# A change to a kernel

A Trainium2 kernel in raw Bass for eight cores. Each change is traced through the code before it is run; then its result is given, and at the end why.

## The reference

~~~python
import jax, jax.numpy as jnp
from jax import lax
import numpy as np
D_MODEL = 2048
BATCH = 8
SEQ = 2048
DEPTH = 4
CHUNK = 64
QBLK = 128
EPS = 1e-6
A_HEADS = 8
A_NOPE = 128
A_ROPE = 64
A_VDIM = 128
A_QLORA = 512
A_KVLORA = 256
ROPE_THETA = 10000.0
B_HEADS = 8
B_HDIM = 128
B_PREV = 8
B_BAND = (B_PREV + 1) * CHUNK
REL_CLIP = 128
SG_WIDTH = D_MODEL
SG_GROUPS = 8
SG_LEN = 128
A_WIDTH = A_HEADS * A_VDIM
B_WIDTH = B_HEADS * B_HDIM
AB_WIDTH = A_WIDTH + B_WIDTH
AB_IN = A_QLORA + A_KVLORA + A_ROPE + 3 * B_WIDTH + AB_WIDTH
N_EVEN = (DEPTH + 1) // 2
N_ODD = DEPTH // 2
kernel_name = "hybrid_mla_bandattn_gmlp_sandwich_adaln"
def rmsnorm(x, g):
    xf = x.astype(jnp.float32)
    y = xf * lax.rsqrt(jnp.mean(xf * xf, axis=-1, keepdims=True) + EPS)
    return y.astype(x.dtype) * g
def layernorm(x, g, b):
    xf = x.astype(jnp.float32)
    mu = jnp.mean(xf, axis=-1, keepdims=True)
    var = jnp.mean(jnp.square(xf - mu), axis=-1, keepdims=True)
    return ((xf - mu) * lax.rsqrt(var + EPS)).astype(x.dtype) * g + b
def rope(x, pos):
    half = x.shape[-1] // 2
    freqs = ROPE_THETA ** (-jnp.arange(half, dtype=jnp.float32) / half)
    ang = pos[:, None] * freqs[None, :]
    cos = jnp.cos(ang)[:, None, :].astype(x.dtype)
    sin = jnp.sin(ang)[:, None, :].astype(x.dtype)
    x1, x2 = x[..., :half], x[..., half:]
    return jnp.concatenate([x1 * cos - x2 * sin, x1 * sin + x2 * cos], axis=-1)
def chunk_causal_attention(q, k, v):
    bsz, s_len, h, dk = q.shape
    nb = s_len // QBLK
    scale = dk ** -0.5
    qb = q.reshape(bsz, nb, QBLK, h, dk).swapaxes(0, 1)
    kchunk = jnp.arange(s_len) // CHUNK
    def one(args):
        qi, i = args
        s = jnp.einsum('bqhd,bkhd->bhqk', qi, k, preferred_element_type=jnp.float32) * scale
        qchunk = (i * QBLK + jnp.arange(QBLK)) // CHUNK
        mask = kchunk[None, :] <= qchunk[:, None]
        p = jax.nn.softmax(jnp.where(mask, s, -jnp.inf), axis=-1)
        return jnp.einsum('bhqk,bkhd->bqhd', p.astype(v.dtype), v)
    o = lax.map(one, (qb, jnp.arange(nb)))
    return o.swapaxes(0, 1).reshape(bsz, s_len, h, v.shape[-1])
def chunk_band_attention(q, k, v, rel_table):
    bsz, s_len, h, d = q.shape
    nc = s_len // CHUNK
    scale = d ** -0.5
    pad = ((0, 0), (B_PREV * CHUNK, 0), (0, 0), (0, 0))
    kp = jnp.pad(k, pad)
    vp = jnp.pad(v, pad)
    rel = (B_PREV * CHUNK + jnp.arange(CHUNK))[:, None] - jnp.arange(B_BAND)[None, :]
    bias = rel_table[:, jnp.clip(rel, -REL_CLIP, REL_CLIP) + REL_CLIP].astype(jnp.float32)
    def one(i):
        qi = lax.dynamic_slice_in_dim(q, i * CHUNK, CHUNK, axis=1)
        kb = lax.dynamic_slice_in_dim(kp, i * CHUNK, B_BAND, axis=1)
        vb = lax.dynamic_slice_in_dim(vp, i * CHUNK, B_BAND, axis=1)
        s = jnp.einsum('bqhd,bkhd->bhqk', qi, kb, preferred_element_type=jnp.float32) * scale + bias[None]
        valid = (i - B_PREV) * CHUNK + jnp.arange(B_BAND) >= 0
        p = jax.nn.softmax(jnp.where(valid[None, None, None, :], s, -jnp.inf), axis=-1)
        return jnp.einsum('bhqk,bkhd->bqhd', p.astype(vb.dtype), vb)
    o = lax.map(one, jnp.arange(nc))
    return o.swapaxes(0, 1).reshape(bsz, s_len, h, d)
def mla_band_mixer(h, w_in, g_q, w_uq, g_kv, w_ukv, rel_table, w_out, pos):
    bsz, s_len, _ = h.shape
    z = h @ w_in
    o1 = A_QLORA
    o2 = o1 + A_KVLORA
    o3 = o2 + A_ROPE
    o4 = o3 + B_WIDTH
    o5 = o4 + B_WIDTH
    o6 = o5 + B_WIDTH
    cq, ckv, kr, bq, bk, bv, gate = jnp.split(z, [o1, o2, o3, o4, o5, o6], axis=-1)
    q = (rmsnorm(cq, g_q) @ w_uq).reshape(bsz, s_len, A_HEADS, A_NOPE + A_ROPE)
    q = jnp.concatenate([q[..., :A_NOPE], rope(q[..., A_NOPE:], pos)], axis=-1)
    kv = (rmsnorm(ckv, g_kv) @ w_ukv).reshape(bsz, s_len, A_HEADS, A_NOPE + A_VDIM)
    kr = rope(kr[:, :, None, :], pos)
    k = jnp.concatenate([kv[..., :A_NOPE], jnp.broadcast_to(kr, (bsz, s_len, A_HEADS, A_ROPE))], axis=-1)
    oa = chunk_causal_attention(q, k, kv[..., A_NOPE:]).reshape(bsz, s_len, A_WIDTH)
    shp = (bsz, s_len, B_HEADS, B_HDIM)
    ob = chunk_band_attention(bq.reshape(shp), bk.reshape(shp), bv.reshape(shp), rel_table)
    ob = ob.reshape(bsz, s_len, B_WIDTH)
    y = jnp.concatenate([oa, ob], axis=-1) * jax.nn.silu(gate)
    return y @ w_out
def spatial_gating_mixer(h, w_in, ln_g, ln_b, w_s, b_s, w_out):
    bsz, s_len, _ = h.shape
    u, v, gate = jnp.split(h @ w_in, 3, axis=-1)
    v = layernorm(v, ln_g, ln_b)
    n = s_len // SG_LEN
    dg = SG_WIDTH // SG_GROUPS
    v = v.reshape(bsz, n, SG_LEN, SG_GROUPS, dg)
    cpos = jnp.arange(SG_LEN) // CHUNK
    mask = cpos[None, :] <= cpos[:, None]
    ws = jnp.where(mask[None], w_s, jnp.zeros((), w_s.dtype))
    sv = jnp.einsum('gij,bnjgd->bnigd', ws, v) + b_s.T[:, :, None]
    y = u * sv.reshape(bsz, s_len, SG_WIDTH) * jax.nn.silu(gate)
    return y @ w_out
def setup_inputs(seed: int = 0) -> dict:
    key = jax.random.key(seed)
    ks = jax.random.split(key, 20)
    f32 = jnp.float32
    nrm = lambda k, shp, s: jax.random.normal(k, shp, f32) * s
    return {
        "x": nrm(ks[0], (BATCH, SEQ, D_MODEL), 1.0),
        "c": nrm(ks[1], (BATCH, D_MODEL), 1.0),
        "w_mod": nrm(ks[2], (DEPTH, D_MODEL, 3 * D_MODEL), 0.5 * D_MODEL ** -0.5),
        "b_mod": nrm(ks[3], (DEPTH, 3 * D_MODEL), 0.01),
        "g_pre": 1.0 + nrm(ks[4], (DEPTH, D_MODEL), 0.05),
        "g_post": 1.0 + nrm(ks[5], (DEPTH, D_MODEL), 0.05),
        "ab_w_in": nrm(ks[6], (N_EVEN, D_MODEL, AB_IN), D_MODEL ** -0.5),
        "a_g_q": 1.0 + nrm(ks[7], (N_EVEN, A_QLORA), 0.05),
        "a_w_uq": nrm(ks[8], (N_EVEN, A_QLORA, A_HEADS * (A_NOPE + A_ROPE)), A_QLORA ** -0.5),
        "a_g_kv": 1.0 + nrm(ks[9], (N_EVEN, A_KVLORA), 0.05),
        "a_w_ukv": nrm(ks[10], (N_EVEN, A_KVLORA, A_HEADS * (A_NOPE + A_VDIM)), A_KVLORA ** -0.5),
        "b_rel_bias": nrm(ks[11], (N_EVEN, B_HEADS, 2 * REL_CLIP + 1), 0.5),
        "ab_w_out": nrm(ks[12], (N_EVEN, AB_WIDTH, D_MODEL), AB_WIDTH ** -0.5),
        "sg_w_in": nrm(ks[13], (N_ODD, D_MODEL, 3 * SG_WIDTH), D_MODEL ** -0.5),
        "sg_ln_g": 1.0 + nrm(ks[14], (N_ODD, SG_WIDTH), 0.05),
        "sg_ln_b": nrm(ks[15], (N_ODD, SG_WIDTH), 0.01),
        "sg_w_s": nrm(ks[16], (N_ODD, SG_GROUPS, SG_LEN, SG_LEN), 0.5 * SG_LEN ** -0.5),
        "sg_b_s": 1.0 + nrm(ks[17], (N_ODD, SG_GROUPS, SG_LEN), 0.05),
        "sg_w_out": nrm(ks[18], (N_ODD, SG_WIDTH, D_MODEL), SG_WIDTH ** -0.5),
    }
def reference(x, c, w_mod, b_mod, g_pre, g_post, ab_w_in, a_g_q, a_w_uq, a_g_kv, a_w_ukv,
              b_rel_bias, ab_w_out, sg_w_in, sg_ln_g, sg_ln_b, sg_w_s, sg_b_s, sg_w_out):
    pos = jnp.arange(x.shape[1], dtype=jnp.float32)
    cs = jax.nn.silu(c)
    for l in range(DEPTH):
        mod = cs @ w_mod[l] + b_mod[l]
        shift, scale, gate = jnp.split(mod[:, None, :], 3, axis=-1)
        h = rmsnorm(x, g_pre[l]) * (1 + scale) + shift
        i = l // 2
        if l % 2 == 0:
            y = mla_band_mixer(h, ab_w_in[i], a_g_q[i], a_w_uq[i], a_g_kv[i], a_w_ukv[i],
                               b_rel_bias[i], ab_w_out[i], pos)
        else:
            y = spatial_gating_mixer(h, sg_w_in[i], sg_ln_g[i], sg_ln_b[i], sg_w_s[i],
                                     sg_b_s[i], sg_w_out[i])
        x = x + gate * rmsnorm(y, g_post[l])
    return x
~~~

## The kernel

This version passes the check below. Parts that the changes do not touch are left out, as marked.

~~~python
import numpy as np
from contextlib import ExitStack
import concourse.bass as bass
import concourse.mybir as mybir
from concourse.bass_utils import run_bass_kernel_spmd
F32 = mybir.dt.float32
BF16 = mybir.dt.bfloat16
AF = mybir.ActivationFunctionType
ALU = mybir.AluOpType
AX = mybir.AxisListType
S = 2048
D = 2048
# ... lines 13 to 29 left out
        self.at = 0
        self.hold = 0
def _merge(d, s):
    for k, v in s.items():
        if d.get(k, 0) < v:
            d[k] = v
class Prog:
    NS = 8
    def __init__(self, nc, es):
# ... lines 39 to 42 left out
        self.dq = ("sp", "pool", "act")
        self.dsem = {q: [es.enter_context(nc.semaphore("d_%s%d" % (q, i))) for i in range(self.NS)] for q in self.dq}
        self.reset()
    def reset(self):
# ... lines 47 to 49 left out
        self.stream = {e: [] for e in ("pe", "act", "dve", "pool", "sp")}
# ... lines 51 to 76 left out
    def op(self, eng, fn, r=(), w=(), wp=(), sig=True, dma=False, wl=False):
# ... lines 78 to 85 left out
        if eng != "pe":
            xs = [t for t in (*r, *w, *wp) if t.psum]
            if xs:
# ... lines 89 to 91 left out
                for t in xs:
                    for d_ in (t.w, t.r, t.pr):
                        for k, v in d_.items():
# ... lines 95 to 102 left out
        for t in (*r, *w, *wp):
            for e2, ps in self.pendset.items():
# ... lines 105 to 115 left out
        if eng == "pe":
            waits.pop("pe", None)
        elif xs:
# ... lines 119 to 130 left out
            else:
                waits.pop(eng, None)
        if dma:
# ... lines 134 to 142 left out
        else:
            pr, pw, pwp = self.pend[eng]
            pr.extend(r)
            pw.extend(w)
            pwp.extend(wp)
            if sig:
# ... lines 149 to 162 left out
    def emit(self, eng, e):
        seen = {}
        for waits, fn, inc in self.stream[eng]:
            for k, v in waits.items():
# ... lines 167 to 176 left out
def build(depth=DEPTH, stop=None):
# ... lines 178 to 180 left out
        return nc.dram_tensor(name, list(shape), dt, kind="ExternalInput").ap()
# ... lines 182 to 185 left out
    w_mod = din("w_mod", [4, D, 6144])
# ... lines 187 to 208 left out
    MROW = dscr("MROW", [12, D], F32)
# ... lines 210 to 220 left out
    with es:
        def sb(name, shape, dt):
            return es.enter_context(nc.sbuf_tensor(name, list(shape), dt))
        A = sb("A", [128, 16 * 2048], BF16)
        A3 = A[:].rearrange("p (k t) -> p k t", t=2048)
        AR = sb("AR", [128, 142 * 512], BF16)
        WB = [AR[:, 8192 * i:8192 * (i + 1)] for i in range(4)]
        SL = [AR[:, 32768 + 4096 * i:32768 + 4096 * (i + 1)] for i in range(8)]
        HB = [AR[:, 65536 + 2048 * i:65536 + 2048 * (i + 1)] for i in range(2)]
        row = AR[0:1, 69632:70656].bitcast(F32)
        brow = AR[0:1, 70656:71680].bitcast(F32)
        grow = AR[0:1, 71680:72704].bitcast(F32)
        PS = es.enter_context(nc.psum_tensor("PS", [128, 4096], F32))
        identb = sb("identb", [128, 128], BF16)
# ... lines 235 to 240 stand in the diff
        lnb_t = AR[:, 69632 + 288:69632 + 320].bitcast(F32)
        st = sb("st", [128, 60], F32)
        P = Prog(nc, es)
        A_t = [[Tok("A%d_%d" % (k, t)) for t in range(16)] for k in range(16)]
        WB_t = [Tok("WB%d" % i) for i in range(4)]
        H_t = [Tok("H%d" % i) for i in range(16)]
        HB_t = [Tok("HB%d" % i) for i in range(2)]
        PS_t = [Tok("PS%d" % i, psum=True) for i in range(8)]
        c_t = Tok("consts")
        st_t = [Tok("st%d" % i) for i in range(5)]
        row_t = Tok("row")
        brow_t = Tok("brow")
        grow_t = Tok("grow")
        M_t = [Tok("M%d" % i) for i in range(12)]
# ... lines 255 to 268 left out
        def H32(i):
            return H(i).bitcast(F32)
# ... lines 271 to 274 left out
        def bank(b):
            return PS[:, b * 512:(b + 1) * 512]
        def Ag(k, g):
            return A_t[k][4 * g:4 * g + 4]
        def mm(o, lhsT, rhs, start, stop, r, w, sig):
            P.op("pe", lambda e: e.matmul(o, lhsT, rhs, start=start, stop=stop), r=r, w=w, sig=sig)
        def act(o, i, func, r, w=(), wp=(), bias=None, scale=None, accum=None):
            kw = {}
            if bias is not None:
                kw["bias"] = bias
            if scale is not None:
                kw["scale"] = scale
            if accum is not None:
                kw["accum_out"] = accum
            P.op("act", lambda e: e.activation(out=o, in_=i, func=func, **kw), r=r, w=w, wp=wp)
        def ts(eng, o, i, s1, s2, op0, op1, r, w=(), wp=()):
            if s2 is None:
                P.op(eng, lambda e: e.tensor_scalar(o, i, s1, None, op0), r=r, w=w, wp=wp)
            else:
                P.op(eng, lambda e: e.tensor_scalar(o, i, s1, s2, op0, op1), r=r, w=w, wp=wp)
        def stt(eng, o, i0, sc, i1, op0, op1, r, w=(), wp=()):
            P.op(eng, lambda e: e.scalar_tensor_tensor(o, i0, sc, i1, op0, op1), r=r, w=w, wp=wp)
        def tt(eng, o, i0, i1, op, r, w=(), wp=()):
            P.op(eng, lambda e: e.tensor_tensor(o, i0, i1, op), r=r, w=w, wp=wp)
# ... lines 299 to 304 left out
        def dma(q, o, i, r=(), w=(), wp=(), slow=False):
            if slow:
                P.op(q, lambda e: e.dma_start(out=o, in_=i, allow_slow_non_contiguous=True), r=r, w=w, wp=wp, dma=True)
            else:
                P.op(q, lambda e: e.dma_start(out=o, in_=i), r=r, w=w, wp=wp, dma=True)
# ... lines 310 to 312 left out
        rr = {"bank": 0, "fm": 0, "w": 0, "st": 0, "b6": 0, "mod": 0}
        def nb():
            b = rr["bank"] % 8
            rr["bank"] += 1
            return b
        def nfm():
            b = 4 * (rr["fm"] % 2)
            rr["fm"] += 1
# ... lines 321 to 323 left out
        WBUF["V2"] = (AR[:, 32768:40960], [H_t[k] for k in range(0, 4)])
        WBUF["V3"] = (AR[:, 40960:49152], [H_t[k] for k in range(4, 8)])
        def wpump(force=-1):
            while plan["issued"] < len(plan["fns"]):
# ... lines 328 to 332 left out
        def wload_generic(buf, issue_fn):
            k = plan["k"]
            plan["k"] += 1
            if P.hook is None:
                plan["fns"].append(issue_fn)
                plan["ready"].append(max(t.at for t in WBUF[buf][1]))
                issue_fn()
            elif plan["issued"] <= k:
                wpump(k)
        def ring():
            rr["w"] += 1
            return "W%d" % ((rr["w"] - 1) % 4)
        def wload(src, nkc, ncols, bufcols=None, col_off=0, buf=None):
            bufcols = bufcols or ncols
            buf = buf or ring()
            ap, toks = WBUF[buf]
            view = ap[:, 0:nkc * bufcols].rearrange("p (k c) -> p k c", c=bufcols)
            def issue():
                P.op("pool", lambda e: e.dma_start(out=view[:, :, col_off:col_off + ncols], in_=src.rearrange("(k p) c -> p k c", p=128)),
                     w=toks, dma=True, wl=True)
            wload_generic(buf, issue)
            return view, toks
        def consts():
            dma("pool", identb[:], ident_d[:, :], w=[c_t])
            mset("dve", onesb[:], 1.0, wp=[c_t])
            mset("dve", onesf[:], 1.0, wp=[c_t])
# ... lines 359 to 364 stand in the diff
                return
            l, cg = mod_seq[n]
            c0 = (cg % 4) * 512
            dma("sp", brow, b_mod[l:l + 1, cg * 512:(cg + 1) * 512], w=[brow_t])
            if cg // 4 == 1:
                dma("sp", grow, g_pre[l:l + 1, c0:c0 + 512], w=[grow_t])
            elif cg // 4 == 2:
                dma("sp", grow, g_post[l:l + 1, c0:c0 + 512], w=[grow_t])
        def mod_group(l, cg, b=None):
            n = rr["mod"]
            assert mod_seq[n] == (l, cg)
            rr["mod"] += 1
# ... lines 377 to 396 stand in the diff
                t.hold += 1
            def go():
                for t in toks:
                    t.hold -= 1
                fn()
            return go
# ... lines 403 to 410 left out
        def b6():
            rr["b6"] += 1
            return (rr["b6"] - 1) % 6
# ... lines 414 to 417 left out
        def rep_load(j, m):
            dma("sp", Fs(j), MROW[m:m + 1, :].broadcast_to([128, D]), r=[M_t[m]], w=F_t(j))
        def norm_stages(l_out, l_next, Xprev, Xnext):
# ... lines 421 to 426 left out
            def load(t_):
                dma("sp", Fs(xs(t_)), Xprev[t_ * 128:(t_ + 1) * 128, :], r=[X_t[id(Xprev)][t_]], w=F_t(xs(t_)))
            def newst(t_):
                si = rr["st"] % 5
                rr["st"] += 1
                cols[t_] = (si, si * 12)
            def s1(t_):
# ... lines 434 to 436 left out
                P.op("dve", lambda e: e.tensor_reduce(st[:, c + 4:c + 5], st[:, c:c + 4], AX.X, ALU.add), r=s_, w=s_)
                act(st[:, c + 5:c + 6], st[:, c + 4:c + 5], AF.Sqrt, r=s_, w=s_, bias=EPS, scale=1.0 / D)
                recip(st[:, c + 6:c + 7], st[:, c + 5:c + 6], r=s_, w=s_)
                stt("dve", x, y, st[:, c + 6:c + 7], x, ALU.mult, ALU.add, r=F_t(ys(t_)) + F_t(xs(t_)) + s_, w=F_t(xs(t_)))
                dma("sp", Xnext[t_ * 128:(t_ + 1) * 128, :], x, r=F_t(xs(t_)), w=[X_t[id(Xnext)][t_]])
            def s2(t_):
# ... lines 443 to 449 left out
                stt("dve", y, x, st[:, c + 9:c + 10], Fs(AR_), ALU.mult, ALU.mult, r=F_t(xs(t_)) + F_t(AR_) + s_, w=F_t(ys(t_)))
                tt("pool", h, y, Fs(BR_), ALU.add, r=F_t(ys(t_)) + F_t(BR_), w=[ht])
                ht.hold += 1
            def s3(t_):
                h, ht = HB[t_ % 2], HB_t[t_ % 2]
                ht.hold -= 1
                for q in range(2):
                    b = 6 + q
                    tp = bank(b).bitcast(BF16)
                    for j in range(8):
                        fc = 8 * q + j
                        o, i_ = tp[:, j * 128:(j + 1) * 128], h[:, fc * 128:(fc + 1) * 128]
                        P.op("pe", lambda e, o=o, i_=i_: e.transpose(o, i_, identb[:]), r=[ht, c_t], w=[PS_t[b]], sig=(j == 7))
# ... lines 463 to 483 left out
        def out_norm(l, w_out_l, Xprev, Xnext, make_h, bufs):
            load, newst, s1, s2, s3, cols, hold2 = norm_stages(l, l + 1, Xprev, Xnext)
            ws = []
            for cg in range(4):
                ws.append(wload(w_out_l[:, cg * 512:(cg + 1) * 512], 16, 512, buf=bufs[cg]))
# ... lines 489 to 502 left out
            for u, (t_, cg) in enumerate(units):
                wv, wt = ws[cg]
                if cg == 0:
                    newst(t_)
                b = b6()
                for kc in range(16):
                    mm(bank(b), A3[:, kc, t_ * 128:(t_ + 1) * 128], wv[:, kc, :], kc == 0, kc == 15,
                       r=[A_t[kc][t_]] + wt, w=[PS_t[b]], sig=(kc == 15))
                si, c = cols[t_]
                j = 1 + t_ % 2
                tt("dve", Fs(j)[:, cg * 512:(cg + 1) * 512], bank(b), Fs(0)[:, cg * 512:(cg + 1) * 512], ALU.mult,
# ... lines 514 to 527 left out
                for fn in tasks.pop(u, []):
# ... lines 529 to 532 left out
        def fm_unit(wv, wt, cols, nkc, rhs_fn, b, tg, M=128):
            for kc in range(nkc):
                rhs, rt = rhs_fn(kc, tg)
                mm(bank(b)[0:M, :], wv[:, kc, cols], rhs, kc == 0, kc == nkc - 1, r=wt + rt, w=[PS_t[b]], sig=(kc == nkc - 1))
            tick()
        def fm_block(wv, wt, cols, nkc, rhs_fn, b0, M=128, banks=None):
            for kc in range(nkc):
                for tg in range(4):
                    rhs, rt = rhs_fn(kc, tg)
                    b = b0 + tg
                    mm(bank(b)[0:M, :], wv[:, kc, cols], rhs, kc == 0, kc == nkc - 1, r=wt + rt, w=[PS_t[b]], sig=(kc == nkc - 1))
        def rhs_A(kc, tg):
            return A3[:, kc, tg * 512:(tg + 1) * 512], Ag(kc, tg)
        def tm_tile(t_, rhs_fn, nkc, lhs_fn):
            b = nb()
            for kc in range(nkc):
                lhsT, lt = lhs_fn(kc, t_)
                rhs, rt = rhs_fn(kc)
                mm(bank(b), lhsT, rhs, kc == 0, kc == nkc - 1, r=lt + rt, w=[PS_t[b]], sig=(kc == nkc - 1))
            return b
        def lhs_A(kc, t_):
            return A3[:, kc, t_ * 128:(t_ + 1) * 128], [A_t[kc][t_]]
# ... lines 555 to 563 left out
        def rope_tm(src, srct, ngr, t_, ta, tb, dst, rtok, wtok):
            cs_ = H32(0)[:, t_ * 64:t_ * 64 + 64]
# ... lines 566 to 568 left out
            tt("dve", ta.rearrange("p (g c) -> p g c", c=32), v3, c_b, ALU.mult, r=srct + [H_t[0]], w=[rtok])
            tt("dve", tb.rearrange("p (g c) -> p g c", c=32), v3, s_b, ALU.mult, r=srct + [H_t[0]], wp=[rtok])
            ta4, tb4_, d4 = [z.rearrange("p (g h c) -> p g h c", h=2, c=32) for z in (ta, tb, dst)]
            tt("dve", d4[:, :, 0, :], ta4[:, :, 0, :], tb4_[:, :, 1, :], ALU.subtract, r=[rtok], w=[wtok])
            tt("dve", d4[:, :, 1, :], ta4[:, :, 1, :], tb4_[:, :, 0, :], ALU.add, r=[rtok], wp=[wtok])
        def even_layer(i, mods, pre):
            w_in = ab_w_in[i]
            tok_split(H_t[1], LRN_t[0:3])
            dma("sp", H32(0), ropecs[:, :], w=[H_t[0]])
            gq_r, gkv_r = H32(1)[:, 0:512], H32(1)[:, 512:768]
            ta_s, tb_s = H32(1)[:, 768:832], H32(1)[:, 832:896]
            dma("sp", gq_r, a_g_q[i:i + 1, :].broadcast_to([128, 512]), w=[LRN_t[0]])
            dma("sp", gkv_r, a_g_kv[i:i + 1, :].broadcast_to([128, 256]), wp=[LRN_t[0]])
            tok_split(row_t, LRN_t[3:6])
            wv, wt = wload(w_in[:, 0:512], 16, 512)
            bb_ = WBUF["W%d" % (rr["w"] % 4)]
            tok_split(bb_[1][0], LRN_t[6:9])
            wv1, wt1 = wload(w_in[:, 512:832], 16, 320)
# ... lines 587 to 596 left out
            def lr_stats(t_, bc, bk):
                cq_s, ckv_s, KT, T3 = sets[t_ % 2]
                sc = H32(1)[:, 896 + 8 * (t_ % 2):904 + 8 * (t_ % 2)]
# ... lines 600 to 604 left out
                stt("dve", cq_s, bank(bc), sc[:, 4:5], gq_r, ALU.mult, ALU.mult, r=[PS_t[bc], LRN_t[0]] + tk, w=[T3[0]])
                stt("dve", ckv_s, bank(bk)[:, 0:256], sc[:, 5:6], gkv_r, ALU.mult, ALU.mult, r=[PS_t[bk], LRN_t[0]] + tk, w=[T3[1]])
                rope_tm(bank(bk)[:, 256:320], [PS_t[bk]], 1, t_, ta_s, tb_s, KT[:, 64:128], RT_t[0], T3[2])
            def lr_trans(t_):
# ... lines 609 to 614 left out
                for j, (i_, tk) in enumerate(srcs):
                    o = tp[:, j * 128:(j + 1) * 128]
                    P.op("pe", lambda e, o=o, i_=i_: e.transpose(o, i_, identb[:]), r=[tk, c_t], w=[PS_t[b]], sig=(j == 7))
# ... lines 618 to 626 left out
            for t_ in range(16):
                if pre is not None:
                    pre(t_ + 3)
                bc = b6()
                for kc in range(16):
                    mm(bank(bc), A3[:, kc, t_ * 128:(t_ + 1) * 128], wv[:, kc, :], kc == 0, kc == 15,
                       r=[A_t[kc][t_]] + wt, w=[PS_t[bc]], sig=(kc == 15))
# ... lines 634 to 636 left out
                bk = b6()
                for kc in range(16):
                    mm(bank(bk)[:, 0:320], A3[:, kc, t_ * 128:(t_ + 1) * 128], wv1[:, kc, :], kc == 0, kc == 15,
                       r=[A_t[kc][t_]] + wt1, w=[PS_t[bk]], sig=(kc == 15))
# ... lines 641 to 645 left out
            tok_join(row_t, LRN_t[3:6])
            tok_join(bb_[1][0], [bb_[1][0]] + LRN_t[6:9])
            bb_[1][0].at = P.nops + 1
            for k in range(2):
                dma("sp", KRz[k][0], ck_ap[:, 4096 + 2048 * k:6144 + 2048 * k], r=ck_tk, w=[KRz[k][1]])
            wkv, wkt = wload(a_w_ukv[i], 2, 2048)
# ... lines 652 to 655 left out
            def wq_issue():
                P.op("pool", lambda e: e.dma_start(out=WBUF[bq_][0][:, 0:6144].rearrange("p (k c) -> p k c", c=1536), in_=a_w_uq[i].rearrange("(k p) c -> p k c", p=128)),
                     w=wqt, dma=True, wl=True)
            wload_generic(bq_, wq_issue)
            def rhs_ckv(kc, tg):
                return ckvn[kc][:, tg * 512:(tg + 1) * 512], ck_tk
            eh = [12, 13, 14, 15]
            ek = 0
            for h in range(8):
# ... lines 665 to 670 left out
                dma("sp", KN[h], H(hi), r=[H_t[hi]], w=[KN_t[h]])
            for t_ in range(16):
                hi = eh[ek % 4]
                ek += 1
                for half in range(2):
                    b = tm_tile(t_, lambda kc: (wkv4[:, kc, 4 * half:4 * half + 4, 128:256], wkt), 2,
                                lambda kc, t2: (ckvn[kc][:, t2 * 128:(t2 + 1) * 128], ck_tk))
                    evac_copy(H(hi)[:, half * 512:half * 512 + 512], bank(b), r=[PS_t[b]], wp=[H_t[hi]])
                dma("sp", VA[t_ * 128:(t_ + 1) * 128, :], H(hi)[:, 0:1024], r=[H_t[hi]], wp=[VA_t])
# ... lines 680 to 682 left out
            def qr_trans():
                t_ = qr_p.pop(0)
                QT = H(3)[:, 512 * (t_ % 2):512 * (t_ % 2) + 512]
                b = nb()
                tp = bank(b).bitcast(BF16)
                for j in range(4):
                    o, i_ = tp[:, j * 128:(j + 1) * 128], QT[:, j * 128:(j + 1) * 128]
                    P.op("pe", lambda e, o=o, i_=i_: e.transpose(o, i_, identb[:]), r=[RT_t[2 + t_ % 2], c_t], w=[PS_t[b]], sig=(j == 3))
# ... lines 691 to 694 left out
                if t_ % 4 == 3:
                    tg = t_ // 4
                    dma("sp", QR[:, :, tg * 512:(tg + 1) * 512].rearrange("j p t -> p j t"), sv, r=[H_t[hs]], wp=QR_t)
            def qr_unit(t_):
                b = nb()
                for kc in range(4):
                    mm(bank(b), cqn[kc][:, t_ * 128:(t_ + 1) * 128], wq4[:, kc, :, 128:192], kc == 0, kc == 3,
                       r=wqt + cq_tk, w=[PS_t[b]], sig=(kc == 3))
                rope_tm(bank(b), [PS_t[b]], 8, t_, H32(2)[:, 0:512], H32(2)[:, 512:1024], H(3)[:, 512 * (t_ % 2):512 * (t_ % 2) + 512],
                        H_t[2], RT_t[2 + t_ % 2])
                qr_p.append(t_)
            for h in range(8):
                hi = eh[ek % 4]
                ek += 1
                for tg in range(4):
                    b = nb()
                    for kc in range(4):
                        mm(bank(b), wq4[:, kc, h, 0:128], cqn[kc][:, tg * 512:(tg + 1) * 512], kc == 0, kc == 3,
                           r=wqt + cq_tk, w=[PS_t[b]], sig=(kc == 3))
                    act(H(hi)[:, tg * 512:(tg + 1) * 512], bank(b), AF.Copy, r=[PS_t[b]], wp=[H_t[hi]])
                    if tg % 2 == 0:
                        qr_unit(2 * h + tg // 2)
                    elif len(qr_p) > 1:
                        qr_trans()
                dma("sp", QN[h], H(hi), r=[H_t[hi]], w=[QN_t[h]])
            qr_trans()
# ... lines 721 to 732 stand in the diff
                        wv_, wt_ = slab(c0 + blk * 128)
                    b0 = nfm()
                    fm_block(wv_, wt_, slice((blk % 4) * 128, (blk % 4) * 128 + 128), 16, rhs_A, b0)
                    o, ot = stage(4 * (blk % 2), 4)
# ... lines 737 to 742 stand in the diff
                    b = tm_tile(t_, lambda kc: (wv_[:, kc, :], wt_), 16, lhs_A)
# ... lines 744 to 749 stand in the diff
            for cg in range(2):
                tm_cols(2880 + cg * 512, evac_copy, BV[:, cg * 512:(cg + 1) * 512], BV_t)
            early(1)
            for cg in (0, 2, 1, 3):
# ... lines 754 to 763 stand in the diff
            for ch in children:
                ch.w = dict(parent.w)
                ch.r = dict(parent.r)
                ch.pr = dict(parent.pr)
                ch.closed = parent.closed
        def tok_join(parent, children):
# ... lines 770 to 779 left out
        PTB_t = [Tok("PTB%d" % k) for k in range(4)]
        TP_t = [Tok("TP%d" % k) for k in range(4)]
        def a_items(n):
            out_ = []
            for G in range(8):
                tiles = [(kt, 0, 256) for kt in range(2 * G)] + [(2 * G, 0, 256), (2 * G + 1, 128, 128)]
                its = []
                for k in range(0, len(tiles), 2):
                    its.append([(kt, c0, N, 256 * j) for j, (kt, c0, N) in enumerate(tiles[k:k + 2])])
                for k, tl in enumerate(its):
                    masks = [(64, off) for kt, c0, N, off in tl if kt >= 2 * G]
                    out_.append(("a", n, G, k == 0, k == len(its) - 1, tl, masks, False))
            return out_
        def b_items(n):
            out_ = []
            for G in range(8):
# ... lines 796 to 798 left out
                elif G > 1:
# ... lines 800 to 806 left out
        def attn(i, KRz):
# ... lines 808 to 834 left out
            tok_split(H_t[14], TP_t + PTB_t[0:2])
            tok_split(H_t[15], bt_t + PTB_t[2:4])
# ... lines 837 to 840 left out
            PTB = [H(14 + k // 2)[:, 1024 + 512 * (k % 2):1536 + 512 * (k % 2)] for k in range(4)]
            TP = [H(14)[:, k * 256:(k + 1) * 256] for k in range(4)]
            bt = [H32(15)[:, k * 256:(k + 1) * 256] for k in range(2)]
# ... lines 844 to 852 left out
            def load_kv(kind, n):
# ... lines 854 to 857 left out
                dma("sp", k_, kd[n], r=[kdt[n]], w=[kt_])
                dma("sp", v_[:, :, 0:128], vd[:, n * 128:(n + 1) * 128].rearrange("(t p) d -> p t d", p=128), r=[vdt], w=[vt_])
                if kind == "b":
                    dma("sp", bt[n % 2], tb4[i, n], w=[bt_t[n % 2]])
# ... lines 862 to 864 left out
            def load_set(kind, m, parts="qrg"):
# ... lines 866 to 871 left out
                if "q" in parts:
                    dma("sp", slots[cq], (QN if kind == "a" else BQ)[n][:, gs], r=[QN_t[n] if kind == "a" else BQ_t[n]], w=[SS_t[cq]])
                if kind == "a" and "r" in parts:
                    dma("sp", slots[cr], QR[n // 2][:, gs], r=[QR_t[n // 2]], w=[SS_t[cr]])
                if "g" in parts:
                    dma("sp", slots[cg_].rearrange("p (b d) -> p b d", d=128), GT[gs, ch_ * 128:(ch_ + 1) * 128].rearrange("(b p) d -> p b d", p=128),
                        r=[GT_t[ch_ // 4]], w=[SS_t[cg_]])
            def early(step):
# ... lines 880 to 884 left out
                elif step == 1:
                    load_kv("b", 0)
                    for m in range(3):
                        load_set("b", m, "q")
                    load_kv("b", 1)
                else:
# ... lines 891 to 897 stand in the diff
                        ws_ = [(3 if q == 0 else 2) * sum(t[2] for t in it[5]) for it in its]
                        tot, c_ = sum(ws_), 0
# ... lines 900 to 907 stand in the diff
                obank = {}
                osince = {}
                todo = []
                blast = [0.0] * 8
                bclk = [0]
                def take():
                    b = min([k for k in range(8) if k not in osince], key=lambda k: (blast[k], k))
                    bclk[0] += 1
                    blast[b] = bclk[0]
                    return b
                def take_o():
                    b = take()
                    osince[b] = True
                    return b
                def free_o(b):
                    bclk[0] += 1
                    blast[b] = bclk[0]
# ... lines 925 to 933 stand in the diff
                    pst = [PS_t[b]]
                    ps = PS[:, b * 512:b * 512 + width]
                    if kind == "a":
                        j_ = st8["a"] % 8
                        st8["a"] += 1
                        pt, ptt = PTA[j_], [PTA_t[j_]]
                    else:
                        j_ = st8["b"] % 4
                        st8["b"] += 1
                        pt, ptt = PTB[j_], [PTB_t[j_]]
# ... lines 944 to 948 left out
                    if kind == "b" and G == 0 and first:
                        ts("dve", bt[n % 2], bt[n % 2], cb_, 1.0 / scl["b"], ALU.subtract, ALU.mult, r=[bt_t[n % 2], c_t], w=[bt_t[n % 2]])
                    kr, krt = KRz[n % 2]
                    for j, (kt, c0, N, off) in enumerate(tl):
                        lastj = j == len(tl) - 1
                        mm(ps[:, off:off + N], k_[:, kt * 128:(kt + 1) * 128], slots[cq][:, qo + c0:qo + c0 + N], True, kind == "b",
                           r=[kt_, SS_t[cq]], w=pst, sig=(kind == "b" and lastj))
                        if kind == "a":
                            mm(ps[:, off:off + N], kr[:, kt * 128:(kt + 1) * 128], slots[cr][:, qo + c0:qo + c0 + N], False, True,
                               r=[krt, SS_t[cr]], w=pst, sig=lastj)
                    if bias:
                        if width == 512:
                            tt("dve", ps.rearrange("p (b c) -> p b c", c=256), ps.rearrange("p (b c) -> p b c", c=256),
                               bt[n % 2].unsqueeze(1).to_broadcast([128, 2, 256]), ALU.add, r=pst + [bt_t[n % 2]])
                        else:
                            for o1, w1 in ((0, 256), (256, 128)):
                                tt("dve", ps[:, o1:o1 + w1], ps[:, o1:o1 + w1], bt[n % 2][:, 0:w1], ALU.add, r=pst + [bt_t[n % 2]])
                    if kind == "a":
                        act(pt[:, 0:width], ps, AF.Exp, r=pst, w=ptt, scale=scl["a"])
                    else:
                        act(pt[:, 0:width], ps, AF.Exp, r=pst + [c_t], w=ptt, scale=scl["b"], bias=cb_)
                    for p0, off in masks:
# ... lines 971 to 978 stand in the diff
                    if first:
                        obank[kind] = take_o()
                    ob = obank[kind]
                    mms = [(kt, c0 // 128 + q, off + 128 * q) for kt, c0, N, off in tl for q in range(N // 128)]
                    for j, (kt, qb, off) in enumerate(mms):
                        lastj = j == len(mms) - 1
                        mm(bank(ob)[:, qb * 129:qb * 129 + 129], pt[:, off:off + 128], v_[:, kt, 0:129], first and j == 0, last and lastj,
                           r=[vt_] + ptt, w=[PS_t[ob]], sig=lastj)
                    if last:
                        evict(x, kind, n, G, ob)
                def evict(x, kind, n, G, ob):
# ... lines 990 to 999 left out
                    for q in range(2):
                        stt("dve", TP[ti][:, q * 128:(q + 1) * 128], O[:, q, 0:128], rc[:, q:q + 1], gsl[:, q * 128:(q + 1) * 128], ALU.mult, ALU.mult,
                            r=[PS_t[ob], st_t[ri], SS_t[cg_]], wp=[TP_t[ti]])
                    free_o(ob)
                    def trans():
                        tb_ = take_o()
                        tp = bank(tb_).bitcast(BF16)
                        for q in range(2):
                            o, i_ = tp[:, q * 128:(q + 1) * 128], TP[ti][:, q * 128:(q + 1) * 128]
                            P.op("pe", lambda e, o=o, i_=i_: e.transpose(o, i_, identb[:]), r=[TP_t[ti], c_t], w=[PS_t[tb_]], sig=(q == 1))
# ... lines 1010 to 1018 left out
                while x < len(items) + LA or todo:
# ... lines 1020 to 1023 left out
                    if x < len(items):
                        s_stage(x)
                    if LA <= x < len(items) + LA:
# ... lines 1027 to 1034 left out
                tok_join(H_t[14], TP_t + PTB_t[0:2])
                tok_join(H_t[15], bt_t + PTB_t[2:4])
            return early, run
        SG_t = [Tok("SG%d" % k) for k in range(8)]
        BN_t = [Tok("BN%d" % k) for k in range(4)]
        def odd_layer(i):
            w_in = sg_w_in[i]
            base = rr["w"] % 4
            rr["w"] += 2
# ... lines 1044 to 1049 left out
            bsr = H32(11)
            bsrow = H32(12)[0:1, :]
            def sgb(k):
                return H(14 + k // 4)[:, (k % 4) * 512:(k % 4) * 512 + 512]
            def prep_load():
                P.op("pool", lambda e: e.dma_start(out=wsb, in_=sg_w_s[i].rearrange("g i j -> i g j")), w=[H_t[10]], dma=True)
                dma("sp", bsrow, sg_b_s[i:i + 1, :], w=[H_t[12]])
                tok_split(row_t, BN_t + [LN_t])
                dma("sp", lng_t, lng_col[:, i * 16:(i + 1) * 16], w=[LN_t])
                dma("sp", lnb_t, lnb_col[:, i * 16:(i + 1) * 16], wp=[LN_t])
            def prep_compute():
                mset("dve", wsb[0:64, :, 64:128], 0.0, w=[H_t[10]])
                for half in range(2):
                    b = b6()
                    for j in range(4):
                        g = half * 4 + j
                        mm(bank(b)[:, j * 128:(j + 1) * 128], wsb[:, g, :], identb[:], True, True, r=[H_t[10], c_t], w=[PS_t[b]], sig=(j == 3))
                    cp("dve", H(10)[:, half * 512:(half + 1) * 512], bank(b), r=[PS_t[b], H_t[10]], w=[H_t[10]])
                for half in range(2):
                    b = b6()
                    mm(bank(b), onesf[0:1, :], bsrow[0:1, half * 512:(half + 1) * 512], True, True, r=[H_t[12], c_t], w=[PS_t[b]], sig=True)
                    cp("dve", bsr[:, half * 512:(half + 1) * 512], bank(b), r=[PS_t[b]], wp=[H_t[11]])
                for half in range(2):
                    b = b6()
                    for j in range(4):
                        g = half * 4 + j
                        mm(bank(b)[:, j * 128:(j + 1) * 128], onesb[:], wsT[:, g, :], True, True, r=[H_t[10], c_t], w=[PS_t[b]], sig=(j == 3))
                    for fc in range(8 * half, 8 * half + 8):
                        g = fc // 2
# ... lines 1079 to 1084 stand in the diff
                for cb in range(4):
                    fc = cg * 4 + cb
                    cs_ = slice(cb * 128, (cb + 1) * 128)
                    ug, ugt = HB[fc % 2], HB_t[fc % 2]
                    if fc == 0:
                        seq = [("u", 0), ("u", 1), ("u", 2), ("g", 0), ("g", 1), ("g", 2), None, ("u", 3), ("g", 3)]
# ... lines 1091 to 1094 left out
                    for it in seq:
                        if it is None:
                            tail_flush()
                            prep_load()
                            for fn in defer:
                                fn()
                            defer = None
                            continue
                        if fc == 0 and it == ("g", 0):
# ... lines 1104 to 1109 stand in the diff
                            ub[tg] = b
                        else:
                            fm_unit(wg, wgt, cs_, 16, rhs_A, b, tg)
                            k_ = sgi % 8
                            sgi += 1
                            act(sgb(k_), bank(b), AF.Silu, r=[PS_t[b]], w=[SG_t[k_]])
                            def prod(tg=tg, k_=k_, ub=ub, ug=ug, ugt=ugt):
                                tt("dve", ug[:, tg * 512:(tg + 1) * 512], bank(ub[tg]), sgb(k_), ALU.mult, r=[PS_t[ub[tg]], SG_t[k_]], wp=[ugt])
# ... lines 1118 to 1121 left out
                    dma("sp", UG[fc], ug, r=[ugt], w=[UG_t[fc]])
# ... lines 1123 to 1127 left out
            for cg in range(4):
                vs.append(wload(w_in[:, 2048 + cg * 512:2048 + (cg + 1) * 512], 16, 512, buf=(Wn(0), Wn(1), "V2", "V3")[cg]))
            bn = AR[:, 69632:70656].bitcast(F32)
            def load_ug(n):
                p = n % 2
                dma("sp", H(12 + p).rearrange("p (c t) -> p c t", t=128), UG[:, :, n * 128:(n + 1) * 128].rearrange("c p t -> p c t"),
                    r=UG_t, w=[H_t[12 + p]])
            def spatial(n, q):
# ... lines 1136 to 1138 left out
                for j in range(4):
                    fc = 4 * q + j
                    mm(bank(b)[:, j * 128:(j + 1) * 128], vn[:, fc * 128:(fc + 1) * 128], wsT[:, fc // 2, :], True, True,
                       r=[H_t[14 + n % 2], H_t[10]], w=[PS_t[b]], sig=(j == 3))
                ti = q % 2
                tmp = bsr[:, ti * 512:(ti + 1) * 512]
                for j in range(4):
                    fc = 4 * q + j
                    stt("dve", tmp[:, j * 128:(j + 1) * 128], bank(b)[:, j * 128:(j + 1) * 128], lng_t[:, fc:fc + 1],
                        Ev[:, fc, :], ALU.mult, ALU.add, r=[PS_t[b], LN_t] + F_t(4), wp=[TM_t[ti]])
                tt("pool", A3[:, 4 * q:4 * q + 4, n * 128:(n + 1) * 128], tmp.rearrange("p (c t) -> p c t", t=128), ug[:, 4 * q:4 * q + 4, :], ALU.mult,
# ... lines 1150 to 1158 left out
            for t_ in range(16):
                c = (t_ % 4) * 32
                s_ = [BN_t[t_ % 4]]
                for cg in range(4):
                    u += 1
                    wv, wt = vs[cg]
                    b = b6()
                    held[cg] = b
                    for kc in range(16):
                        mm(bank(b), A3[:, kc, t_ * 128:(t_ + 1) * 128], wv[:, kc, :], kc == 0, kc == 15,
                           r=[A_t[kc][t_]] + wt, w=[PS_t[b]], sig=(kc == 15))
                    P.op("dve", lambda e, o=bn[:, c + cg * 6:c + cg * 6 + 6], i_=bank(b): e.bn_stats(o, i_), r=[PS_t[b]],
                         w=s_ if cg == 0 else [], wp=[] if cg == 0 else s_)
                    if cg == 3:
# ... lines 1173 to 1175 left out
                        stt("dve", bn[:, c + 28:c + 29], bn[:, c + 24:c + 25], -1.0, bn[:, c + 27:c + 28], ALU.mult, ALU.mult, r=s_, w=s_)
# ... lines 1177 to 1182 left out
                    for fn in tasks.pop(u, []):
# ... lines 1184 to 1187 left out
            tail.append((max(tasks) - u, lambda: (tok_join(H_t[11], TM_t), tok_join(row_t, BN_t + [LN_t]))))
# ... lines 1189 to 1191 left out
        def whole():
            consts()
            chk("const")
            for cg in (4, 5, 6, 7, 0, 1, 2, 3):
                mod_group(0, cg)
            chk("mod")
# ... lines 1198 to 1214 stand in the diff
                    bufs = odd_layer(i)
                    w_out_l = sg_w_out[i]
                chk("mix%d" % l)
                Xnext = out if l + 1 == depth else XS[(l + 1) % 2]
                out_norm(l, w_out_l, Xcur, Xnext, l + 1 < depth, bufs)
                chk("out%d" % l)
                Xcur = Xnext
            tail_flush()
        def reset_all():
# ... lines 1224 to 1229 stand in the diff
            plan["k"] = 0
            plan["issued"] = 0
            tail[:] = []
        for pass_ in range(2):
            try:
                whole()
# ... lines 1236 to 1240 left out
        fin = {}
        for t in X_t[id(out)]:
            _merge(fin, t.w)
        P.stream["sp"].append((fin, None, None))
        with nc.Block() as block:
            @block.tensor
            def _(e):
                P.emit("pe", e)
            @block.scalar
            def _(e):
                P.emit("act", e)
            @block.vector
            def _(e):
                P.emit("dve", e)
            @block.gpsimd
            def _(e):
                P.emit("pool", e)
            @block.sync
            def _(e):
                P.emit("sp", e)
        build.stats = {e: len(s) for e, s in P.stream.items()}
    return nc
def _host_inputs(inputs, b):
# ... lines 1264 to 1287 left out
    d = {
        "x": x, "ccol": col(c),
        "w_mod": inputs["w_mod"], "b_mod": inputs["b_mod"],
# ... lines 1291 to 1298 left out
    return {k: np.ascontiguousarray(np.asarray(v, dtype=f)) for k, v in d.items()}
_NC = {}
def kernel(**inputs):
    inputs = {k: np.asarray(v) for k, v in inputs.items()}
# ... lines 1303 to 1317 left out
~~~

## The check

Each version is built for the chip and then run in the instruction-level simulator with its race detector on. The run must end, and the outputs must be finite and agree with the reference within bounds. A version can fail by a data race, a semaphore race, a deadlock, NaN or inf, wrong values, a read of memory that it has not written, or a refusal by the build. The simulator fills memory that was never written with NaN and refuses most reads of bytes that still belong to an earlier tile.

## Change 1, to the kernel above

~~~diff
--- before.py
+++ after.py
@@ -235,6 +235,7 @@
         onesb = sb("onesb", [128, 128], BF16)
         onesf = sb("onesf", [128, 128], F32)
         csT = sb("csT", [128, 16], BF16)
+        csF = sb("csF", [128, 16], F32)
         ccol_t = AR[:, 71680:71712].bitcast(F32)
         crep_t = sb("crep_t", [128, 16], F32)
         lng_t = AR[:, 69632 + 256:69632 + 288].bitcast(F32)
@@ -359,6 +360,7 @@
             dma("sp", ccol_t, ccol[:, :], w=[grow_t])
             dma("sp", crep_t[:], crep[:, :], wp=[c_t])
             act(csT[:], ccol_t, AF.Silu, r=[grow_t], wp=[c_t])
+            act(csF[:], ccol_t, AF.Silu, r=[grow_t], wp=[c_t])
         mod_seq = [(0, cg) for cg in (4, 5, 6, 7, 0, 1, 2, 3, 8, 9, 10, 11)] + [(l, cg) for l in (1, 2, 3) for cg in range(12)]
         def mod_pre(n):
             if n >= len(mod_seq):
@@ -377,20 +379,42 @@
             if n == 0:
                 mod_pre(0)
             wv, wt = wload(w_mod[l, :, cg * 512:(cg + 1) * 512], 16, 512)
-            kind = cg // 4
-            c0 = (cg % 4) * 512
             if b is None:
                 b = nb()
             for kc in range(16):
                 mm(bank(b)[0:1, :], csT[:, kc:kc + 1], wv[:, kc, :], kc == 0, kc == 15, r=wt + [c_t], w=[PS_t[b]], sig=(kc == 15))
-            tt("dve", row, bank(b)[0:1, :], brow, ALU.add, r=[PS_t[b], brow_t], w=[row_t])
+            mod_fin(n, l, cg, b)
+        def mod_fin(n, l, cg, b):
+            kind = cg // 4
+            c0 = (cg % 4) * 512
+            tt("dve", brow, bank(b)[0:1, :], brow, ALU.add, r=[PS_t[b], brow_t], w=[brow_t])
             if kind == 1:
-                stt("dve", row, row, 1.0, grow, ALU.add, ALU.mult, r=[row_t, grow_t], w=[row_t])
+                stt("dve", brow, brow, 1.0, grow, ALU.add, ALU.mult, r=[brow_t, grow_t], w=[brow_t])
             elif kind == 2:
-                tt("dve", row, row, grow, ALU.mult, r=[row_t, grow_t], w=[row_t])
+                tt("dve", brow, brow, grow, ALU.mult, r=[brow_t, grow_t], w=[brow_t])
             m = l * 3 + kind
-            dma("sp", MROW[m:m + 1, c0:c0 + 512], row, r=[row_t], wp=[M_t[m]])
+            dma("sp", MROW[m:m + 1, c0:c0 + 512], brow, r=[brow_t], wp=[M_t[m]])
             mod_pre(n + 1)
+        fills = []
+        def fill():
+            if fills:
+                fills.pop(0)()
+        def mod_dve(acc, acct, get_bank, buf=None):
+            n = rr["mod"]
+            rr["mod"] += 1
+            l, cg = mod_seq[n]
+            wv, wt = wload(w_mod[l, :, cg * 512:(cg + 1) * 512], 16, 512, buf=buf)
+            def part(q):
+                for kc in range(4 * q, 4 * q + 4):
+                    if kc == 0:
+                        ts("dve", acc, wv[:, 0, :], csF[:, 0:1], None, ALU.mult, None, r=wt + [c_t], w=acct)
+                    else:
+                        stt("dve", acc, wv[:, kc, :], csF[:, kc:kc + 1], acc, ALU.mult, ALU.add, r=wt + [c_t] + acct, w=acct)
+            def fin():
+                b = get_bank()
+                mm(bank(b), onesf[:], acc, True, True, r=acct + [c_t], w=[PS_t[b]], sig=True)
+                mod_fin(n, l, cg, b)
+            fills.extend([lambda q=q: part(q) for q in range(4)] + [fin])
         tail = []
         def later(toks, fn):
             for t in toks:
@@ -721,12 +745,19 @@
             tok_join(H_t[3], RT_t[2:4])
             chk("q")
             early, at_run = attn(i, KRz)
+            slabs = [0, 0]
             def stage(k, n):
                 return H(12 + k // 4)[:, 512 * (k % 4):512 * (k % 4) + 512 * n], PTA_t[k:k + n]
             def slab(c0):
-                if len(mods) > 12:
-                    mods.pop(0)()
-                return wload(w_in[:, c0:c0 + 512], 16, 512)
+                while fills:
+                    fill()
+                w_ = wload(w_in[:, c0:c0 + 512], 16, 512)
+                for _ in range(2 if slabs[0] in (2, 5) else 1):
+                    if slabs[1] < mods:
+                        mod_dve(H32(14)[:, 512:1024], PTB_t[0:2], nb)
+                        slabs[1] += 1
+                slabs[0] += 1
+                return w_
             def fm_cols(c0, dst, dst_t):
                 for blk in range(8):
                     if blk % 4 == 0:
@@ -737,6 +768,8 @@
                     for tg in range(4):
                         evac_copy(o[:, tg * 512:(tg + 1) * 512], bank(b0 + tg), r=[PS_t[b0 + tg]], w=[ot[tg]])
                     dma("sp", dst[blk], o, r=ot, w=[dst_t[blk]])
+                    fill()
+                    fill()
             def tm_cols(c0, fn, dst, dst_t):
                 wv_, wt_ = slab(c0)
                 for t_ in range(16):
@@ -744,6 +777,7 @@
                     o, ot = stage(t_ % 8, 1)
                     fn(o, bank(b), r=[PS_t[b]], w=ot)
                     dma("sp", dst[t_ * 128:(t_ + 1) * 128, :], o, r=ot, wp=[dst_t])
+                    fill()
             fm_cols(832, BQ, BQ_t)
             early(0)
             fm_cols(1856, BK, BK_t)
@@ -754,10 +788,10 @@
                 tm_cols(3904 + cg * 512, lambda o, i_, r, w: act(o, i_, AF.Silu, r=r, w=w), GT[:, cg * 512:(cg + 1) * 512], GT_t[cg])
                 if cg == 2:
                     early(2)
-            while len(mods) > 12:
-                mods.pop(0)()
+            while fills:
+                fill()
             chk("inproj")
-            at_run(mods)
+            at_run()
         bt_t = [Tok("bt%d" % i) for i in range(2)]
         def tok_split(parent, children):
             assert not parent.hold
@@ -891,7 +925,7 @@
                     for m in range(3):
                         load_set("a", m, "g")
                         load_set("b", m, "g")
-            def run(mods):
+            def run():
                 items = []
                 for n in range(8):
                     for q, its in enumerate((a_items(n), b_items(n))):
@@ -900,8 +934,6 @@
                         for w_, it in zip(ws_, its):
                             items.append((n + (c_ + 0.5 * w_) / tot + 0.04 * q, q, it))
                             c_ += w_
-                if mods:
-                    items += [(0.4 + 0.5 * k, 2, ("m",)) for k in range(len(mods))]
                 items = [it[2] for it in sorted(items, key=lambda z: z[:2])]
                 st8 = {"a": 0, "b": 0, "tp": 0, "rc": 0}
                 live = {}
@@ -925,9 +957,6 @@
                     del osince[b]
                 def s_stage(x):
                     it = items[x]
-                    if it[0] == "m":
-                        mods.pop(0)(take())
-                        return
                     kind, n, G, first, last, tl, masks, bias = it
                     width = max(t[3] + t[2] for t in tl)
                     b = take()
@@ -971,8 +1000,6 @@
                         mset("pool", pt[p0:p0 + 64, off:off + 64], 0.0, w=ptt)
                 def pv_stage(x):
                     it = items[x]
-                    if it[0] == "m":
-                        return
                     kind, n, G, first, last, tl, masks, bias = it
                     pt, ptt = live.pop(x)
                     k_, kt_, v_, vt_ = kv(kind, n)
@@ -1079,6 +1106,8 @@
                         stt("dve", Ev[:, fc, :], bank(b)[:, (g % 4) * 128:(g % 4 + 1) * 128], lnb_t[:, fc:fc + 1],
                             bsr[:, g * 128:(g + 1) * 128], ALU.mult, ALU.add, r=[PS_t[b], H_t[11], LN_t], wp=F_t(4))
             sgi = 0
+            nun = 0
+            nmod = 12 if i == 0 else 4
             for cg in range(4):
                 wu, wut = wload(w_in[:, cg * 512:(cg + 1) * 512], 16, 512, buf=Wn(2 * (cg % 2)))
                 wg, wgt = wload(w_in[:, 4096 + cg * 512:4096 + (cg + 1) * 512], 16, 512, buf=Wn(2 * (cg % 2) + 1))
@@ -1104,6 +1133,10 @@
                             tok_split(H_t[14], SG_t[0:4])
                             tok_split(H_t[15], SG_t[4:8])
                         kind, tg = it
+                        nun += 1
+                        fill()
+                        if nun >= 10 and (nun - 10) % 9 == 0 and (nun - 10) // 9 < nmod:
+                            mod_dve(H32(13)[:, 0:512], [H_t[13]], b6, buf="V2" if (nun // 9) % 2 else "V3")
                         b = b6()
                         if kind == "u":
                             fm_unit(wu, wut, cs_, 16, rhs_A, b, tg)
@@ -1198,17 +1231,9 @@
             step0 = norm0()
             Xcur = x_in
             for l in range(depth):
-                mods = []
-                if l == 0:
-                    mods = [(lambda b=None, cg=cg: mod_group(0, cg, b)) for cg in range(8, 12)]
-                    mods += [(lambda b=None, l1=l1, cg=cg: mod_group(l1, cg, b)) for l1 in (1, 2) for cg in range(12)]
-                elif l == 2:
-                    mods = [(lambda b=None, cg=cg: mod_group(3, cg, b)) for cg in range(12)]
                 i = l // 2
                 if l % 2 == 0:
-                    even_layer(i, mods, step0 if l == 0 else None)
-                    while mods:
-                        mods.pop(0)()
+                    even_layer(i, 12, step0 if l == 0 else None)
                     bufs = [ring() for _ in range(4)]
                     w_out_l = ab_w_out[i]
                 else:
@@ -1224,6 +1249,7 @@
             P.reset()
             for t in Tok.ALL:
                 t.reset()
+            fills[:] = []
             for d_ in (rr, ev):
                 for k_ in d_:
                     d_[k_] = 0
~~~

### Trace

1. Hunks in order.
- `csF`: a new SBUF tensor [128,16] fp32.
- `consts`: a second Silu from `ccol_t` into `csF`.
- `mod_group`: its tail becomes `mod_fin`, which works in `brow` instead of `row`.
- `fills`/`fill`/`mod_dve`: four DVE parts, then one fp32 matmul against `onesf`.
- `slab`: flushes the queue, loads its slab, then queues one or two modulation groups with accumulator `H32(14)[:, 512:1024]`, tokens `PTB_t[0:2]`.
- `fm_cols`, `tm_cols`: `fill()` calls. A flush stands before `at_run()`.
- Attention loses its "m" items.
- `odd_layer`: groups in V2/V3 with accumulator `H32(13)[:, 0:512]` and banks from `b6`.
- `whole`: passes 12. `reset_all`: empties `fills`.

2. Space, in bytes per partition. A 65536, AR 145408, `identb` 256, `onesb` 256, `onesf` 512, `csT` 32, `csF` 64, `crep_t` 64, `st` 240. The sum is 212368. The Trainium skill puts usable SBUF at about 208 KiB, roughly 212800, so about 450 bytes remain.

3. Who writes `csF` before its first read? `act(csF[:], ccol_t, AF.Silu, r=[grow_t], wp=[c_t])`. Each reader lists `c_t`. `ccol_t` lies in the `grow` columns, and the first `dma("sp", grow, ... w=[grow_t])` carries the token that both activations read.

4. `mod_fin` in place. For n, `brow` was loaded by `mod_pre(n)`. DVE adds the PSUM row into it with `w=[brow_t]`, the store has `r=[brow_t]`, and then `mod_pre(n + 1)` loads with `w=[brow_t]`, so the load waits for the store's completion. The token supplies the wait. `grow` is read under `grow_t` before its next load. `row_t` drops out, which matters because the odd layer splits it into `BN_t + [LN_t]` while groups still run. `bn` is 69632:70656 and `brow` begins at 70656, so the bytes are apart.

5. Group counts. `mod_seq` has 12 + 36 = 48 entries.
- The start uses 0..7.
- Even 0 takes 12, n = 8..19: (0,8..11), (1,0..7).
- Odd 0 takes n = 20..31: (1,8..11), (2,0..7).
- Even 1 takes n = 32..43.
- Odd 1 takes four, n = 44..47: (3,8..11).

`out_norm(0)` needs the gate of layer 0 and shift and scale of layer 1, all within n ≤ 19. `out_norm(1)` needs n ≤ 31 and `out_norm(2)` n ≤ 43. Are there enough slabs? `fm_cols` twice gives 4, BV 2, GT 4: ten, plus the doubles at indices 2 and 5, so 12.

6. Could a queued part read a ring buffer that has been reloaded? Slab 0 takes Wj, its group Wj+1. Index 2 takes three buffers. The next `slab` begins `while fills: fill()` before any `wload`, so every reader is recorded first. In the second pass the early issue is gated by `plan["ready"]`, the last access position recorded in the first pass, and those reads are counted in it. Wait sets name only operations already recorded, so hoisted pool DMAs close no cycle.

7. Two groups in one slab share the accumulator. The queue is first in, first out: parts 0..3 and `fin` of n, then part 0 of n+1 with `w=acct`. That write waits for the matmul that read `acc` with `r=acct`. The region `H(14)[:, 1024:2048]` is exactly PTB[0] and PTB[1]; `attn` has split H14 before the first slab, TP covers 0:1024 and stages use H12/H13. The flush before `at_run()` ends the use before `s_stage` writes PTB.

8. Operands. `ts` and `stt` take bf16 weights, a [128,1] fp32 scalar and an fp32 accumulator, all SBUF from partition 0, so no quadrant mismatch arises. The matmul is fp32 [128,128] by [128,512], one bank, start and stop true. It sums the partitions, and `bank(b)[0:1, :]` is read, so k = kc*128 + p is covered in full. Consecutive in-place DVE updates need the same-engine wait, since the drain is no data fence on the Trainium skill's account of VectorE; acct is in both r and w. The lines deciding `waits.pop(eng, None)` are left out, so this is not settled from them. The surviving chain `recip` then `stt` on `s_` depends on the same path.

9. Odd layer, timing of fills. fc 0 has 8 units, so `nun` is 8 at its end, and `None` has run `tail_flush()`. At `nun` = 10 a group is queued; units 11..15 run its five fills. The next comes at 19, a middle one at 55 with fills at 56..60, the last at 109 with fills at 110..114. There are 16 × 8 = 128 units, so nothing is left for the v phase, and `load_ug` into H13 comes later.

10. Odd layer, buffers. `(nun // 9) % 2`: 10 gives V2, 19 gives V3, 28 V2, 109 V3. V2 is H0..3 and V3 H4..7. Ev is H8/H9, `wsb` H10, `bsr` H11, `bsrow` H12, `sgb` H14/H15. The `vs` loads of V2 and V3 follow the loop and carry the same H tokens. The normalisation tail's F slots are flushed before `nun` = 10.

11. Does the extra `b6()` in `fin` overwrite a held `ub` bank? Six banks rotate. With the printed fc 0 order, u0,u1,u2,g0,g1,g2, the distance from u to its g is 3. Even with all four u first it is 4, and one extra allocation makes 5; reuse needs 6. Two `fin` calls are nine units apart, so at most one falls in such a window. The order for later fc and whether `prod` is deferred there are in left-out lines. The printed `defer = None` shows deferral within fc 0 ending at its `None` entry.

12. In the input projection `fin` takes `nb()` after the evacuations are recorded, and `PS_t` orders it. Removed "m" items held no wait that others used: `take()` banks were marked by `PS_t`, and each M row's readers go through `M_t[m]`.

13. Weighing. No printed line yields a fault. The riskiest accesses are the extra `b6` bank among held u banks, bounded at distance 5 under the orders considered, and the accumulator chain, closed by `r=... + acct, w=acct`. Hidden unit orders leave some doubt. The forecast is that the version passes.

Verdict before the run: it passes the check (chance of passing: 80 in 100).

### Result

The version passed the check.

## Why change 1 passed

A near version gave wrong values:

~~~text
output 0 (8, 2048, 2048): relative error 8.055e-02 (under 2e-2 is asked for); farthest at (6, 1906, 688): 0.2709585428237915 for -0.8449405431747437
~~~

From that version to this one:

~~~diff
--- before.py
+++ after.py
@@ -750,6 +750,8 @@
                 return H(12 + k // 4)[:, 512 * (k % 4):512 * (k % 4) + 512 * n], PTA_t[k:k + n]
             def slab(c0):
+                while fills:
+                    fill()
                 w_ = wload(w_in[:, c0:c0 + 512], 16, 512)
-                for _ in range(2 if mods > 10 - slabs[0] else 1):
+                for _ in range(2 if slabs[0] in (2, 5) else 1):
                     if slabs[1] < mods:
                         mod_dve(H32(14)[:, 512:1024], PTB_t[0:2], nb)
~~~

The fragile place is the reuse of ring buffers while `part` closures still wait in `fills`. A closure reads `wv` only when `fill()` pops it, so a later `wload` of that buffer is recorded ahead of it and takes no wait for it. The rule comes from the code: token waits cover recorded operations only. `while fills: fill()` at the head of `slab` records every reader before the next `wload`.

In the near version `mods > 10 - slabs[0]` is true with `mods` = 12 from the first slab, so each of the first six slabs takes three ring buffers and queues ten fills. An `fm_cols` slab pops eight. The backlog after slabs 0 to 3 is 2, 4, 6, 8. The last eight are parts 2, 3 and `fin` of group 6 and all five of group 7. Slab 4 makes ring allocations 12, 13, 14; allocation 14 is the buffer of allocation 10, group 6. Its parts 2 and 3 then multiply group 9's weights. They are ordered after that load, so there is no race but finite wrong modulation: relative error 8.055e-02.

In the passing version only index 2 leaves a backlog, of two, and the flush empties it. The schedule alone would also avoid the overwrite by this count; not run.

On a chip. No chip run of this version is shown, and a pass in the simulator leaves that open.

The trace in hindsight. The forecast was right. Step 6 decided it: it asked whether a queued part could read a reloaded ring buffer and closed that with `while fills: fill()` before any `wload`, the same line the near version lacked. Steps 8 and 11 rested in part on left-out lines: the handling of `waits.pop(eng, None)`, and the unit order and deferral of `prod` after fc 0. The pass settles both doubts for the simulator only.

To carry over. When work that reads a ring buffer is queued as closures and recorded later, count queued against popped closures per trip, and check that all readers are recorded before the ring comes round to that buffer.
